# Feed-forward block: third column group of the down projection joins the seven-product scheme from the first hidden block, with block 0's operand sums split in two

A Trainium2 kernel in Tile, reviewed for correctness before it was run.

## The reference

~~~python
import math
import jax, jax.numpy as jnp
from jax import lax
import numpy as np
D_MODEL = 2048
BATCH = 1
SEQ = 256
DEPTH = 2
HEAD_DIM = 128
MIX_WIDTH = D_MODEL
ATTN_HEADS = (MIX_WIDTH // 2) // HEAD_DIM
ATTN_WIDTH = ATTN_HEADS * HEAD_DIM
GMLP_WIDTH = MIX_WIDTH - ATTN_WIDTH
GMLP_GROUPS = 8
GMLP_GROUP_DIM = GMLP_WIDTH // GMLP_GROUPS
CHUNK = 128
DILATED_BRANCHES = ((128, 1), (512, 4), (2048, 16))
ROPE_THETA = 10000.0
D_FF = 4 * D_MODEL
NORM_EPS = 1e-6
LN_EPS = 1e-5
IN_WIDTH = 3 * ATTN_WIDTH + 2 * GMLP_WIDTH
kernel_name = "hybrid_dilated_attn_gmlp_trunk"
def rms_norm(x, g):
    xf = x.astype(jnp.float32)
    y = xf * lax.rsqrt(jnp.mean(xf * xf, axis=-1, keepdims=True) + NORM_EPS)
    return (y * g.astype(jnp.float32)).astype(x.dtype)
def layer_norm(x, g, b):
    xf = x.astype(jnp.float32)
    mu = jnp.mean(xf, axis=-1, keepdims=True)
    xc = xf - mu
    var = jnp.mean(xc * xc, axis=-1, keepdims=True)
    y = xc * lax.rsqrt(var + LN_EPS) * g.astype(jnp.float32) + b.astype(jnp.float32)
    return y.astype(x.dtype)
def rotary(x, pos):
    half = HEAD_DIM // 2
    inv_freq = ROPE_THETA ** (-jnp.arange(half, dtype=jnp.float32) / half)
    ang = pos.astype(jnp.float32)[:, None] * inv_freq[None, :]
    cos = jnp.cos(ang)[None, :, None, :]
    sin = jnp.sin(ang)[None, :, None, :]
    xf = x.astype(jnp.float32)
    x1, x2 = xf[..., :half], xf[..., half:]
    return jnp.concatenate([x1 * cos - x2 * sin, x2 * cos + x1 * sin], axis=-1).astype(x.dtype)
def dilated_branch(q, k, v, window, dilation):
    B, S, H, Dh = q.shape
    blk = window // dilation
    span = dilation * blk
    s_pad = -(-S // span) * span
    nb = s_pad // span
    pad = ((0, 0), (0, s_pad - S), (0, 0), (0, 0))
    def blocks(t):
        return jnp.pad(t, pad).reshape(B, nb, blk, dilation, H, Dh)
    def with_prev(t):
        prev = jnp.concatenate([jnp.zeros_like(t[:, :1]), t[:, :-1]], axis=1)
        return jnp.concatenate([prev, t], axis=2)
    qb = blocks(q)
    kc = with_prev(blocks(k))
    vc = with_prev(blocks(v))
    scores = jnp.einsum('bnqrhd,bnkrhd->bnrhqk', qb, kc,
                        preferred_element_type=jnp.float32) * (Dh ** -0.5)
    qi = jnp.arange(blk)[:, None]
    kj = jnp.arange(2 * blk)[None, :]
    dist = qi - kj + blk
    key_idx = jnp.arange(nb)[:, None, None] * blk - blk + kj[None]
    valid = (dist >= 0)[None] & (dist <= blk)[None] & (key_idx >= 0)
    scores = jnp.where(valid[None, :, None, None], scores, -jnp.inf)
    m = jnp.max(scores, axis=-1, keepdims=True)
    p = jnp.exp(scores - m)
    l = jnp.sum(p, axis=-1, keepdims=True)
    o = jnp.einsum('bnrhqk,bnkrhd->bnqrhd', p / l, vc.astype(jnp.float32))
    lse = jnp.transpose((m + jnp.log(l))[..., 0], (0, 1, 4, 2, 3))
    o = o.reshape(B, s_pad, H, Dh)[:, :S]
    lse = lse.reshape(B, s_pad, H)[:, :S]
    return o, lse
def dilated_attention(q, k, v):
    outs, lses = [], []
    for window, dilation in DILATED_BRANCHES:
        o, lse = dilated_branch(q, k, v, window, dilation)
        outs.append(o)
        lses.append(lse)
    w = jax.nn.softmax(jnp.stack(lses, axis=0), axis=0)
    return jnp.einsum('nbsh,nbshd->bshd', w, jnp.stack(outs, axis=0))
def chunked_gmlp(u, v, ln_g, ln_b, w_s, b_s):
    B, S, _ = u.shape
    nc = S // CHUNK
    v = layer_norm(v.reshape(B, S, GMLP_GROUPS, GMLP_GROUP_DIM), ln_g, ln_b)
    v = v.reshape(B, nc, CHUNK, GMLP_GROUPS, GMLP_GROUP_DIM)
    causal = jnp.tril(jnp.ones((CHUNK, CHUNK), dtype=w_s.dtype))
    sp = jnp.einsum('gts,bcsgd->bctgd', w_s * causal[None], v) \
        + jnp.transpose(b_s)[None, None, :, :, None]
    out = u.reshape(B, nc, CHUNK, GMLP_GROUPS, GMLP_GROUP_DIM) * sp
    return out.reshape(B, S, GMLP_WIDTH)
def setup_inputs(seed: int = 0) -> dict:
    key = jax.random.key(seed)
    ks = jax.random.split(key, 13)
    f32 = jnp.float32
    nrm = lambda k, shape, s: jax.random.normal(k, shape, f32) * s
    return {
        "x": nrm(ks[0], (BATCH, SEQ, D_MODEL), 1.0),
        "norm1_g": 1.0 + nrm(ks[1], (DEPTH, D_MODEL), 0.02),
        "w_in": nrm(ks[2], (DEPTH, D_MODEL, IN_WIDTH), D_MODEL ** -0.5),
        "gmlp_ln_g": 1.0 + nrm(ks[3], (DEPTH, GMLP_GROUPS, GMLP_GROUP_DIM), 0.02),
        "gmlp_ln_b": nrm(ks[4], (DEPTH, GMLP_GROUPS, GMLP_GROUP_DIM), 0.02),
        "w_spatial": nrm(ks[5], (DEPTH, GMLP_GROUPS, CHUNK, CHUNK), CHUNK ** -0.5),
        "b_spatial": 1.0 + nrm(ks[6], (DEPTH, GMLP_GROUPS, CHUNK), 0.1),
        "w_out": nrm(ks[7], (DEPTH, MIX_WIDTH, D_MODEL), MIX_WIDTH ** -0.5),
        "norm2_g": 1.0 + nrm(ks[8], (DEPTH, D_MODEL), 0.02),
        "w_up": nrm(ks[9], (DEPTH, D_MODEL, D_FF), D_MODEL ** -0.5),
        "w_down": nrm(ks[10], (DEPTH, D_FF, D_MODEL), D_FF ** -0.5),
        "final_g": 1.0 + nrm(ks[11], (D_MODEL,), 0.02),
    }
def reference(x, norm1_g, w_in, gmlp_ln_g, gmlp_ln_b, w_spatial, b_spatial,
              w_out, norm2_g, w_up, w_down, final_g):
    B, S, _ = x.shape
    pos = jnp.arange(S, dtype=jnp.int32)
    splits = [ATTN_WIDTH, 2 * ATTN_WIDTH, 3 * ATTN_WIDTH, 3 * ATTN_WIDTH + GMLP_WIDTH]
    for l in range(DEPTH):
        h = rms_norm(x, norm1_g[l])
        z = h @ w_in[l]
        q, k, v, gu, gv = jnp.split(z, splits, axis=-1)
        heads = (B, S, ATTN_HEADS, HEAD_DIM)
        q = rotary(q.reshape(heads), pos)
        k = rotary(k.reshape(heads), pos)
        attn = dilated_attention(q, k, v.reshape(heads)).reshape(B, S, ATTN_WIDTH)
        gm = chunked_gmlp(jax.nn.gelu(gu), jax.nn.gelu(gv), gmlp_ln_g[l], gmlp_ln_b[l],
                          w_spatial[l], b_spatial[l])
        mix = jnp.concatenate([attn.astype(x.dtype), gm.astype(x.dtype)], axis=-1)
        x = x + mix @ w_out[l]
        h2 = rms_norm(x, norm2_g[l])
        x = x + jnp.square(jax.nn.relu(h2 @ w_up[l])) @ w_down[l]
    return rms_norm(x, final_g)
_drawn_inputs = setup_inputs
def setup_inputs(seed=0):
    import zlib
    import numpy as np
    out = dict(_drawn_inputs(seed))
    spreads = {}
    factors = {'norm1_g': 3.218, 'gmlp_ln_g': 7.991, 'gmlp_ln_b': 8.0, 'final_g': 8.41, 'norm2_g': 8.0}
    for name, (base, spread) in spreads.items():
        noise = np.random.default_rng([zlib.crc32(name.encode()), seed]).standard_normal(out[name].shape)
        drawn = base * np.exp(spread * noise) if base else spread * noise
        out[name] = __import__('jax').numpy.asarray(drawn.astype(out[name].dtype))
    for name, factor in factors.items():
        out[name] = (out[name] * factor).astype(out[name].dtype)
    return out
~~~

## The kernel before

This version passed the check below.

Parts that the change does not touch are left out, as marked.

~~~python
import math
from contextlib import ExitStack
import concourse.bass as bass
import concourse.tile as tile
from concourse import mybir
from concourse._compat import with_exitstack
F32 = mybir.dt.float32
F32R = mybir.dt.float32r
I32 = mybir.dt.int32
AF = mybir.ActivationFunctionType
OP = mybir.AluOpType
AX = mybir.AxisListType
P = 128
D = 2048
S = 256
DEPTH = 2
KC = D // P
NH = 8
AW = NH * P
INW = 5 * AW
DFF = 4 * D
NORM_EPS = 1e-6
LN_EPS = 1e-5
SCALE = P ** -0.5
GC0 = math.sqrt(2.0 / math.pi)
GC1 = GC0 * 0.044715
MAGIC = float(0x5F3759DF)
BRANCHES = ((128, 1), (512, 4), (2048, 16))
NEG = -1.0e30
RAW_BUFS = 7
HI_BUFS = 6
LO_BUFS = 6
FRONT = ("cosR", "nr", "rv2", "rt2", "nhalf", "mx", "den")
BUDGET = 1.2
ORDER = {1: ((7, 10), (13, 14)), 6: ((12, 15), (2, 3), (7, 8)), 7: ((7, 10), (2, 3)), 8: ()}
FINAL = (7, 7, 6)
LAST = (4, 6, 8, 10, 0, 2, 12, 14)
USUAL = ((7, 9), (2, 3), (13, 14))
WARM = 11
HALVES = 5
BEHIND, BETWEEN = 3, 2
D_SCORES, D_NORM, D_TURN, D_VALUES = 2, 1, 3, 2
def constants():
    import numpy as np
    half = P // 2
    inv = (10000.0 ** (-np.arange(half, dtype=np.float64) / half)).astype(np.float32)
    ang = (np.arange(S, dtype=np.float32)[:, None] * inv[None, :]).astype(np.float64)
    cos, sin = np.cos(ang).T, np.sin(ang).T
    cos = np.concatenate([cos, cos], 0)
    sin = np.concatenate([-sin, sin], 0)
    d = P + np.arange(P)[:, None] - np.arange(2 * P)[None, :]
    n = np.zeros(d.shape)
    for window, dilation in BRANCHES:
        n += (d >= 0) & (d <= window) & (d % dilation == 0)
    mask = np.where(n > 0, np.log(np.maximum(n, 1)), NEG)
    tri = np.triu(np.ones((P, P)))
    return np.concatenate([cos, sin, mask, tri, np.eye(P)], 1).astype(np.float32)
@with_exitstack
def trunk(ctx: ExitStack, tc: tile.TileContext, layout, xT, consts, gains, w, b_sp, w_sp, out):
    nc = tc.nc
    ctx.enter_context(tc.manual_schedule())
    cp = ctx.enter_context(tc.tile_pool(name="cp", bufs=1))
    wp = ctx.enter_context(tc.tile_pool(name="wp", bufs=1))
    fp = ctx.enter_context(tc.tile_pool(name="fp", bufs=1))
    hp = ctx.enter_context(tc.tile_pool(name="hp", bufs=1))
    tp = ctx.enter_context(tc.tile_pool(name="tp", bufs=1))
    dp = ctx.enter_context(tc.tile_pool(name="dp", bufs=1, space=bass.MemoryType.DRAM))
    pacc = ctx.enter_context(tc.tile_pool(name="pacc", bufs=1, space=bass.MemoryType.PSUM))
    paux = ctx.enter_context(tc.tile_pool(name="paux", bufs=4, space=bass.MemoryType.PSUM))
    vec, act, pe = nc.vector, nc.scalar, nc.tensor
    ARENA = {}
    for tag, size, copies in (("spb", 1024, 1), ("wsp", 1024, 1), ("vt", 2048, 1), ("k", 512, 2), ("tmpA", 1024, 1),
                              ("q", 512, 1), ("p1", 512, 1), ("p0", 256, 1), ("pt", 384, 2), ("tmpB", 1024, 1)):
        ARENA[tag] = [sum(a[1] * a[2] for a in ARENA.values()), size, copies, 0]
    FIRST = 4096
    shared = [None]
    ar = tp.tile([P, sum(a[1] * a[2] for a in ARENA.values()) - FIRST], F32, name="ar")
    inner_flat = ar[:, 0:2048]
    inner = inner_flat.rearrange("p (k t) -> p k t", k=NH)
    stage, stage_one = ar[:, 2048:3840], ar[:, 3840:4096]
    rest_sums = ar[:, 4096:5120].rearrange("p (k t) -> p k t", k=4)
    def new_shared(dtype):
        shared[0] = tp.tile([P, FIRST], dtype, name="shared", tag="shared", bufs=1)
    def t32(name, shape, bufs=1, tag=None):
        if (tag or name) in ARENA:
            a = ARENA[tag or name]
            o = a[0] + a[3] % a[2] * a[1]
            a[3] += 1
            t = shared[0][:, o:o + math.prod(shape)] if o < FIRST else ar[:, o - FIRST:o - FIRST + math.prod(shape)]
            return t if len(shape) == 1 else t.rearrange("p (a b) -> p a b", a=shape[0])
        pool = fp if (tag or name) in FRONT else tp
        return pool.tile([P, *shape], F32, name=name, tag=tag or name, bufs=bufs)
    bank_at = [0]
    def acc_bank(i=None, of=4):
        if i is None:
            i = bank_at[0] = (bank_at[0] + 1) % of
        return pacc.tile([P, 512], F32, name=f"acc{i}", tag=f"acc{i}")
    def aux_bank():
        return paux.tile([P, 512], F32, name="aux", tag="aux")
    class Sub:
        loads, frees = True, 1
        def __init__(self, *spec):
            self.i = len(layout)
            self.kc, self.n = spec[-2:]
            layout.append(spec)
        def load(self, parts):
            self.raw = wp.tile([P, 1024], F32, name="raw", tag="raw", bufs=RAW_BUFS)
            m = 1024 // parts
            for j in range(parts):
                nc.sync.dma_start(self.raw[:, j * m:(j + 1) * m], w[self.i][:, j * m:(j + 1) * m])
        def high(self, parts, between=None):
            self.h = wp.tile([P, 1024], F32R, name="hi", tag="hi", bufs=HI_BUFS)
            self.hi = self.h.rearrange("p (k n) -> p k n", n=self.n)
            m = 1024 // parts
            for j in range(parts):
                if between and j:
                    between()
                act.activation(self.h[:, j * m:(j + 1) * m], self.raw[:, j * m:(j + 1) * m], AF.Copy)
        def low(self, parts, between=None):
            lo = wp.tile([P, 1024], F32R, name="lo", tag="lo", bufs=LO_BUFS)
            self.lo = lo.rearrange("p (k n) -> p k n", n=self.n)
            m = 1024 // parts
            for j in range(parts):
                r = slice(j * m, (j + 1) * m)
                if between and j:
                    between()
                vec.tensor_tensor(lo[:, r], self.raw[:, r], self.h[:, r].bitcast(F32), op=OP.subtract)
    class Top(Sub):
        def high(self, parts):
            h = wp.tile([P, 1024], F32R, name="hi", tag="hi", bufs=HI_BUFS)
            self.hi = h[:, 0:512].rearrange("p (k n) -> p k n", k=2)
            act.activation(self.hi, self.left(), AF.Copy)
        def low(self, parts):
            lo = wp.tile([P, 1024], F32R, name="lo", tag="lo", bufs=LO_BUFS)
# ... lines 135 to 143 left out
    class Sums(Sub):
        loads = False
        def __init__(self, top, bottom, second):
            self.top, self.bottom, self.second = top, bottom, second
            self.n = 512
        def high(self, parts):
            t, b = self.top, self.bottom
            self.raw = (b if self.second else t).raw
# ... lines 152 to 158 left out
    con = cp.tile([P, 1024], F32, name="con")
    cols = cp.tile([P, (2 * DEPTH + 1) * KC + 2 * DEPTH * NH], F32, name="cols")
    g_all = cols[:, 0:(2 * DEPTH + 1) * KC].rearrange("p (a b) -> p a b", b=KC)
    lnb = cols[:, (2 * DEPTH + 1) * KC:].rearrange("p (a b c) -> p a b c", a=DEPTH, b=2)
    cos, sin = con[:, 0:256], con[:, 256:512]
    mask, tri, ident = con[:, 512:768], con[:, 768:896], con[:, 896:1024]
    ones = cp.tile([P, P], F32, name="ones")
    x = cp.tile([P, KC, S], F32, name="x")
    hs = hp.tile([P, KC, 2, S], F32R, name="hs")
    warm = cp.tile([P, 2], F32, name="warm")
    queue, due, behind = [], [], []
    now = [0]
    def later(delay, cost, fn):
        queue.append((now[0] + delay, cost, fn))
    def soon(delay, fn):
# ... lines 174 to 178 left out
    def run_queue(budget):
        while queue and queue[0][0] <= now[0] and budget > 0:
            _, cost, fn = queue.pop(0)
            budget -= cost
# ... lines 183 to 191 left out
    class Norm:
# ... lines 193 to 206 left out
        def square(self, c, alone=False):
# ... lines 208 to 215 left out
            else:
                vec.tensor_tensor(self.acc[0], self.acc[0], sq, op=OP.add)
        def gain(self, c):
            for j in range(c, c + 2):
                act.activation(x[:, j, :], x[:, j, :], AF.Copy, scale=g_all[:, self.g, j:j + 1])
        def fold(self):
            a, = self.acc
            vec.tensor_tensor(a[:, 0, :], a[:, 0, :], a[:, 1, :], op=OP.add)
            self.folded = True
        def factor(self, root=None):
            ps = aux_bank()
            parts = [a[:, j, :] for a in self.acc for j in range(1 if self.folded else 2)]
            for n, a in enumerate(parts):
                for tt in range(2):
                    pe.matmul(ps[:, tt:tt + 1], lhsT=a[:, tt * P:(tt + 1) * P], rhs=ones[:, 0:1],
                              start=(n == 0 and tt == 0), stop=(n == len(parts) - 1), skip_group_check=True)
            self.r = t32("nr", [2])
            rsqrt(vec, self.r, ps[:, 0:2], 1.0 / D, NORM_EPS, [2], root)
        def spread(self, copy=True):
# ... lines 235 to 241 left out
            act.activation(self.R, self.ps[:, 0:S], AF.Copy)
    def rsqrt(e, y, src, scale, eps, shape, root=None):
        tag = "x".join(map(str, shape))
        v = t32("rv", shape, tag=f"rv{tag}")
        t = t32("rt", shape, tag=f"rt{tag}")
        if root is not None:
            act.activation(y, src, AF.Sqrt, bias=root, scale=scale)
        vec.tensor_scalar(v, src, scale, eps, op0=OP.mult, op1=OP.add)
        if root is not None:
            vec.reciprocal(y, y)
        else:
            vec.tensor_scalar(t.bitcast(I32), v.bitcast(I32), 1, None, op0=OP.logical_shift_right)
            e.tensor_scalar(y.bitcast(I32), t.bitcast(I32), -1.0, MAGIC, op0=OP.mult, op1=OP.add)
        for _ in range(3 if root is None else 1):
            if e is vec:
                vec.scalar_tensor_tensor(t, y, -0.5, y, op0=OP.mult, op1=OP.mult)
                vec.tensor_tensor(t, t, v, op=OP.mult)
                vec.scalar_tensor_tensor(y, t, 1.5, y, op0=OP.add, op1=OP.mult)
                continue
            e.tensor_tensor(t, y, y, op=OP.mult)
            e.tensor_tensor(t, t, v, op=OP.mult)
            e.tensor_scalar(t, t, -0.5, 1.5, op0=OP.mult, op1=OP.add)
            e.tensor_tensor(y, y, t, op=OP.mult)
    steps = []
    left_over = []
    summed, sum_parts = [True], [None]
    def sums_ready():
        run_until(lambda: summed[0])
    def collect(fn, *args, **kw):
        n = len(steps)
        fn(*args, **kw)
        part = steps[n:]
        del steps[n:]
        return part
    def transposed(name, l, row0, nk, col0, ncols, moving, after, between=None, apart=False, of=4, cols=None):
        cols = cols or range(0, ncols, 256)
        order = [(c, k) for c in cols for k in range(0, nk, 4)]
        if between:
            h = nk // 8
            order[h:2 * h], order[2 * h:3 * h] = order[2 * h:3 * h], order[h:2 * h]
        accs = {}
        for n, (c, k0) in enumerate(order):
            if between and n == nk // 4:
                mark(between)
            wt = Sub(name, l, row0 + k0 * P, col0 + c, 4, 256)
            def mm(wt=wt, k0=k0, c=c):
                two = apart and c == cols[-1]
                if k0 == 0:
                    accs[c] = [acc_bank(of=of), acc_bank(of=of)] if two else acc_bank(of=of)
                ps = accs[c]
                for cb in range(2):
                    o = ps[cb][:, 0:S] if two else ps[:, cb * S:(cb + 1) * S]
                    for k in range(4):
                        xs = moving(k0 + k)
                        hi, lo = (t[:, k, cb * P:(cb + 1) * P] for t in (wt.hi, wt.lo))
                        first, last = k0 + k == 0 and (two or cb == 0), k0 + k == nk - 1
                        for j, (lhs, rhs) in enumerate(((hi, 0), (lo, 0), (hi, 1))):
                            if left_over and 3 * k + j == BETWEEN:
                                for call in left_over:
                                    call()
                                left_over.clear()
                            pe.matmul(o, lhsT=lhs, rhs=xs[:, rhs, :], start=(first and j == 0), stop=(last and j == 2),
                                      skip_group_check=True)
            steps.append((wt, mm, (lambda c=c: after(c, accs[c])) if k0 + 4 == nk else None))
    def fast(name, l, row0, col0, tiles, slots, fresh, last, done):
        o = []
        for p in range(2):
            top, bottom = (cls(name, l, row0 + (4 * h + 2 * p) * P, col0, 2, 512) for h, cls in enumerate((Top, Bottom)))
            upper, lower = Sums(top, bottom, False), Sums(top, bottom, True)
            def mm(p=p, top=top, bottom=bottom, upper=upper, lower=lower):
# ... lines 312 to 317 left out
                calls = []
                def product(n, a, lower_rows, tt, b, cols):
                    for k in range(2):
                        xh, xl = (a[:, 4 * lower_rows + 2 * p + k, i, tt * P:(tt + 1) * P] for i in range(2))
# ... lines 322 to 335 left out
    def natural(name, l, col0, ncols, after):
        for c in range(0, ncols, 512):
            acc = [None]
            for k0 in range(0, KC, 2):
                wt = Sub(name, l, k0 * P, col0 + c, 2, 512)
                def mm(wt=wt, k0=k0, acc=acc):
                    if k0 == 0:
                        acc[0] = [acc_bank(), acc_bank()]
                    for k in range(2):
                        for tt in range(2):
# ... lines 346 to 351 left out
                            pe.matmul(ps, lhsT=xl, rhs=hi, start=False, stop=(k0 + k == KC - 1))
                steps.append((wt, mm, (lambda c=c, acc=acc: after(c, acc[0])) if k0 + 2 == KC else None))
    def mark(fn):
        steps.append((None, fn, None))
    def from_hs(k):
        return hs[:, k, :, :]
    def from_tiles(tiles, n):
        return lambda k: tiles[k // n][0][:, k % n, :, :]
    def new_half(cell):
        cell[0] = tp.tile([P, NH, 2, S], F32R, name="half", tag="half", bufs=2)
    def gelu(z, u, then):
        act.activation(u, z, AF.Square)
        def inner():
            vec.scalar_tensor_tensor(u, u, GC0 / (4 * GC1), z, op0=OP.add, op1=OP.mult)
            act.activation(u, u, AF.Tanh, scale=8 * GC1)
            soon(1, outer)
        def outer():
            then(u, z)
        soon(1, inner)
    def pair(ps):
        return ps.rearrange("p (a b) -> p a b", a=2)
    def update(norm, c, ps, final, last):
        alone = last and final and c == KC - 2
        for j in range(2) if alone else [slice(0, 2)]:
            xj = x[:, c + j, :] if alone else x[:, c:c + 2, :]
            vec.tensor_tensor(xj, xj, ps[j][:, 0:S] if alone else pair(ps)[:, j, :], op=OP.add)
        if final:
            if not last:
# ... lines 380 to 383 left out
    def layer(l, n1, n2, n3, last):
        par = {}
        def start():
            if l == 0:
                nc.scalar.dma_start(con, consts)
            new_shared(F32)
            sb = t32("spb", [NH, P])
            nc.scalar.dma_start(sb, bass.AP(tensor=b_sp.tensor, offset=b_sp.offset + l * AW,
                                            ap=[[0, P], [P, NH], [1, P]]))
            ws = t32("wsp", [NH, P])
            nc.scalar.dma_start(ws, w_sp[l])
            par["spb"], par["wsp"] = sb, ws
            nc.gpsimd.tensor_tensor(ws, ws, tri[:, None, :].to_broadcast([P, NH, P]), op=OP.mult)
            par["vt"] = t32("vt", [2, AW])
            par["heads"] = par["normed"] = 0
        def shift():
            for i in range(2):
# ... lines 401 to 403 left out
                for g in range(4 * i, 4 * i + 4):
                    sb = par["spb"][:, g, :]
                    vec.scalar_tensor_tensor(sb, ps[:, (g - 4 * i) * P:(g - 4 * i + 1) * P], lnb[:, l, 1, g:g + 1], sb,
                                             op0=OP.mult, op1=OP.add)
        if l:
            mark(start)
# ... lines 410 to 412 left out
        def after_v(c, ps):
            if l == 0 and c == 0:
                soon(7, lambda: values_in(c, ps))
            else:
# ... lines 417 to 427 left out
        def after_qk(name, j, ps):
# ... lines 429 to 435 left out
            vec.tensor_tensor(sw, sw, n1.sin[:, None, :].to_broadcast([P, 2, S]), op=OP.mult)
            vec.tensor_tensor(o, o, sw, op=OP.add)
            qk[name] = o
            if name == "q":
                q, k = qk["q"], qk["k"]
                later(D_SCORES, 3.0, lambda: scores(j, q, k))
        def scores(j, q, k):
            if turned:
# ... lines 444 to 454 left out
            for n, (s, p, w) in enumerate(((s1, p1, S), (s0, p0, P))):
                vec.scalar_tensor_tensor(p, s[:, 0:2 * w].rearrange("p (a b) -> p a b", a=2), SCALE,
                                         mask[:, None, 2 * P - w:].to_broadcast([P, 2, w]), op0=OP.mult, op1=OP.add)
                vec.tensor_reduce(m[:, n, :], p, axis=AX.X, op=OP.max, negate=True)
                for h in range(2):
                    act.activation(p[:, h, :], p[:, h, :], AF.Exp, bias=m[:, n, h:h + 1],
                                   accum_out=den[:, n, h:h + 1])
            later(D_NORM, 1.5, lambda: normalise(j, p1, p0, den))
        def normalise(j, p1, p0, den):
            vec.reciprocal(den, den)
            for n, p in enumerate((p1, p0)):
                for h in range(2):
                    act.activation(p[:, h, :], p[:, h, :], AF.Copy, scale=den[:, n, h:h + 1])
            later(D_TURN, 0.5, lambda: turn(j, p1, p0))
        def turn(j, p1, p0):
            pts = []
            for h in range(2):
                ps = aux_bank()
                for n, src in enumerate((p0[:, h, :], p1[:, h, 0:P], p1[:, h, P:S])):
                    pe.transpose(ps[:, n * P:(n + 1) * P], src, ident)
                pt = t32("pt", [3 * P], bufs=2)
                act.activation(pt, ps[:, 0:3 * P], AF.Copy)
                pts.append(pt)
            turned.append((j, pts))
            if j == 3:
                later(D_VALUES, 1.0, lambda: values(*turned.pop()))
        def values(j, pts):
            ps = aux_bank()
# ... lines 483 to 492 left out
            par["heads"] += 1
        def to_half(t, c, src, wait=False):
            act.activation(t[:, c:c + 2, 0, :], src, AF.Copy)
            def low():
                vec.tensor_tensor(t[:, c:c + 2, 1, :], src, t[:, c:c + 2, 0, :].bitcast(F32), op=OP.subtract)
            if wait:
                behind.append((now[0] + 1, low))
            else:
                low()
        def after_gv(c, ps):
# ... lines 503 to 505 left out
            def then(u, z):
                run_until(lambda: par["heads"] == 4)
                if c == 0:
                    par["y"] = t32("gy", [2, AW], tag="vt")
                    par["mv"] = t32("mv", [2, NH, 2])
                vec.scalar_tensor_tensor(par["y"][:, :, c:c + 512], u, 1.0, z, op0=OP.add, op1=OP.mult)
                later(1, 1.5, lambda: stats(c // P))
            gelu(z, u, then)
        def stats(g0):
# ... lines 515 to 519 left out
            for tt in range(2):
                for g in range(4):
                    vec.bn_aggr(mv[:, tt, g0 + g, :], st[:, tt, g, :])
            later(0, 1.0, lambda: layer_norm(g0))
        def layer_norm(g0):
            y, mv = par["y"], par["mv"]
            r = t32("lr", [2, 4])
            rsqrt(nc.gpsimd, r, mv[:, :, g0:g0 + 4, 1], 1.0, LN_EPS, [2, 4])
            for g in range(4):
                for tt in range(2):
                    yg = y[:, tt, (g0 + g) * P:(g0 + g + 1) * P]
                    nc.gpsimd.tensor_scalar(yg, yg, mv[:, tt, g0 + g, 0:1], r[:, tt, g:g + 1],
                                            op0=OP.subtract, op1=OP.mult)
            par["normed"] += 4
        def spatial(g0):
            run_until(lambda: par["normed"] > g0)
            ps = aux_bank()
            for h in range(2):
                for c in range(2):
                    pe.matmul(ps[:, (2 * h + c) * P:(2 * h + c + 1) * P],
                              lhsT=par["y"][:, c, (g0 + h) * P:(g0 + h + 1) * P],
                              rhs=par["wsp"][:, g0 + h, :], start=(h == 0 and c == 0), stop=True, skip_group_check=True)
            return ps
        def after_gu(c, ps):
            z, u = t32("uz", [2, S], tag="tmpB"), t32("ug", [2, S], tag="tmpA")
            vec.scalar_tensor_tensor(z, pair(ps), 0.5, n1.R[:, None, :].to_broadcast([P, 2, S]), op0=OP.mult, op1=OP.mult)
            def then(u, z):
                ps = spatial(c // P)
                vec.scalar_tensor_tensor(u, u, 1.0, z, op0=OP.add, op1=OP.mult)
                soon(1, lambda: gate(c // P, u, ps))
            gelu(z, u, then)
        def gate(g0, u, ps):
            sp = t32("sp", [2, S], tag="cross", bufs=2)
            for h in range(2):
                g = g0 + h
                vec.scalar_tensor_tensor(sp[:, h, :].rearrange("p (a b) -> p a b", a=2),
                                         ps[:, h * S:(h + 1) * S].rearrange("p (a b) -> p a b", a=2),
                                         lnb[:, l, 0, g:g + 1],
                                         par["spb"][:, g, None, :].to_broadcast([P, 2, P]),
                                         op0=OP.mult, op1=OP.add)
            vec.tensor_tensor(u, u, sp, op=OP.mult)
            if mix_g[0] is None:
                new_half(mix_g)
            to_half(mix_g[0], g0, u)
        base = len(steps)
        natural("w_in", l, 2 * AW, AW, after_v)
        d = 0
        if l == 0:
            d = 9
            for i in range(KC // 4):
                hook(base + 6 + i, lambda i=i: (n1.square(4 * i), n1.square(4 * i + 2)))
            hook(base + 4, start)
        hook(base + d + 2, n1.fold)
        hook(base + d + 3, n1.factor)
        hook(base + d + 6, rope)
        hook(base + d + 8, shift)
        for j in range(4):
            transposed("w_in", l, 0, KC, AW + j * 256, 256, from_hs, lambda c, ps, j=j: after_qk("k", j, ps))
            transposed("w_in", l, 0, KC, j * 256, 256, from_hs, lambda c, ps, j=j: after_qk("q", j, ps))
        natural("w_in", l, 4 * AW, AW, after_gv)
        transposed("w_in", l, 0, KC, 3 * AW, AW, from_hs, after_gu)
        both = from_tiles([mix_a, mix_g], NH)
        transposed("w_out", l, 0, KC, 0, D, both, lambda c, ps: update(n2, c // P, ps, True, False), between=flush)
        hid = [[None] for _ in range(8)]
        def wide(t):
            return t[:, None, :].to_broadcast([P, 2, S])
        def squared():
            n2.spread()
            n2.r2, n2.R2 = t32("nr2", [2]), t32("nR2", [S])
            act.activation(n2.r2, n2.r, AF.Square)
            act.activation(n2.R2, n2.R, AF.Square)
        def after_down(e, c, ps):
            if e == 8:
                update(n3, c, ps, True, last)
            elif c < 12:
                vec.tensor_tensor(pair(ps), pair(ps), wide(n2.R2), op=OP.mult)
                update(n3, c, ps, False, last)
            elif e == 1:
                act.activation(rest_sums[:, c - 12:c - 10, :], pair(ps), AF.Copy)
            else:
                y = rest_sums[:, c - 12:c - 10, :]
                vec.tensor_tensor(y, y, pair(ps), op=OP.add)
        def rest_in(c):
            y = rest_sums[:, c - 12:c - 10, :]
            vec.tensor_tensor(y, y, wide(n2.R2), op=OP.mult)
            vec.tensor_tensor(x[:, c:c + 2, :], x[:, c:c + 2, :], y, op=OP.add)
        def after_up(e):
            def f(c, ps):
                if hid[e][0] is None:
                    new_half(hid[e])
                z = inner[:, c // P:c // P + 2, :]
                if e < 7:
                    act.activation(z, pair(ps), AF.Relu)
                else:
                    vec.scalar_tensor_tensor(z, pair(ps), 0.0, wide(n2.R), op0=OP.max, op1=OP.mult)
                act.activation(z, z, AF.Square)
                to_half(hid[e][0], c // P, z, True)
                if c == 768:
                    summed[0] = False
                    if e == 0:
                        new_shared(F32R)
                        sum_parts[0] = shared[0].rearrange("p (k h t) -> p k h t", k=NH, h=2)
                    later(1, 1.5, sums)
            return f
        def sums():
            a11, a12, a21, a22 = (inner[:, 4 * k:4 * k + 4, t * P:(t + 1) * P] for t in range(2) for k in range(2))
            vec.tensor_tensor(a22, a21, a22, op=OP.add)
            vec.tensor_tensor(a21, a11, a21, op=OP.subtract)
            vec.tensor_tensor(a11, a22, a11, op=OP.subtract)
            vec.tensor_tensor(a12, a12, a11, op=OP.subtract)
            def parts(k):
                to_half(sum_parts[0], k, inner[:, k:k + 2, :])
                summed[0] = k == 6
            for k in range(0, 8, 2):
                later(0, 0.6, lambda k=k: parts(k))
        def combine(place, c, banks, o=None):
            d1, d2, d3, d5, d7, d6, d4 = (place[:, 256 * n:256 * (n + 1)] for n in range(7))
            p1, p2, p3, p5, p7, p6, p4 = o or (d1, d2, d3, d5, d7, d6, d4)
            if o:
                act.activation(d1, p1, AF.Copy)
            vec.tensor_tensor(d2, d1, p2, op=OP.add)
            vec.tensor_tensor(d6, d1, p6, op=OP.add)
            vec.tensor_tensor(d7, d6, p7, op=OP.add)
            vec.tensor_tensor(d6, d6, p5, op=OP.add)
            vec.tensor_tensor(d3, d6, p3, op=OP.add)
            vec.tensor_tensor(d4, d7, d4, op=OP.subtract)
            if o:
                vec.tensor_tensor(d4, d4, p4, op=OP.subtract)
            vec.tensor_tensor(d7, d7, p5, op=OP.add)
            def scale():
                for tt, out in enumerate(((d2, d3), (d4, d7))):
                    for d in out:
                        act.activation(d, d, AF.Copy, scale=n2.r2[:, tt:tt + 1])
            soon(3, scale)
            wait = 6 if o else 7
            soon(wait, lambda: turn_back(c, d2, d4, banks[0]))
            soon(wait + (1 if o else 2), lambda: turn_back(c + 2, d3, d7, banks[1]))
        def turn_back(c, first, second, bank):
            ps = bank()
            for j in range(2):
                for tt, src in enumerate((first, second)):
                    o = j * S + tt * P
                    pe.transpose(ps[:, o:o + P], src[:, j * P:(j + 1) * P], ident)
            soon(1, lambda: update(n3, c, ps, False, last))
        def halves(bank):
            return [bank[:, 0:256], bank[:, 256:512]]
        held = []
        def sevenths():
            if not held:
                held.extend(h for _ in range(4) for h in halves(aux_bank()))
            return held[6:8]
        def slots_first():
            seventh = sevenths()[1]
            return held[0:6] + [seventh]
        def slots_other(g, banks):
            seventh = sevenths()[g - 1]
            banks[:] = [acc_bank(1 - bank_at[0]), acc_bank(2), acc_bank(3)]
            return [h for b in banks for h in halves(b)] + [seventh]
        far = [dp.tile([P, 256 if g == 0 else 7 * 256], F32, name=f"far{l}{g}") for g in range(3)]
        def put(e, g, r):
            src = stage[:, r] if g else stage_one
            nc.gpsimd.dma_start(far[g][:, r], src, **({} if e == max(g, 1) else {"accum_op": OP.add}))
        def seventh_out(e, o):
            act.activation(stage_one, o[6], AF.Copy)
            put(e, 0, slice(0, 256))
        def first_done(e):
            def f(o):
                if e < 7:
                    soon(5, lambda: seventh_out(e, o))
                else:
                    soon(10, lambda: nc.gpsimd.dma_start(stage[:, 1536:1792], far[0]))
                    soon(15, lambda: combine(stage, 0, [aux_bank] * 2, o))
                    for i, c in enumerate((12, 14)):
                        soon(17 + 2 * i, lambda c=c: rest_in(c))
            return f
        def other_done(e, g, banks):
            here = [lambda i=i: acc_bank(i) for i in (2, 3)]
            def rest(o):
                act.activation(stage[:, 1536:1792], o[6], AF.Copy)
                for i in range(4):
                    soon(2 * i, lambda r=slice(512 * i, min(512 * (i + 1), 1792)): move(r))
                if e == FINAL[g]:
                    soon(9, lambda: combine(stage, 4 * g, here))
            def move(r):
                if e < FINAL[g]:
                    put(e, g, r)
                else:
                    nc.gpsimd.dma_start(stage[:, r], far[g][:, r], accum_op=OP.add)
            def f(o):
                for i in range(3):
                    act.activation(stage[:, 512 * i:512 * (i + 1)], banks[i], AF.Copy)
                soon(5, lambda: rest(o))
            return f
        base = len(steps)
        for e in range(9):
            up, down, quick = [], [], []
            if e == 8:
                mark(lambda: bank_at.__setitem__(0, 1))
            if e < 8:
                up = collect(transposed, "w_up", l, 0, KC, e * 1024, 1024, from_hs, after_up(e), of=2)
            if e:
                w = 512 * len(ORDER.get(e, USUAL))
                hidden = [hid[e - 1]]
                down = collect(transposed, "w_down", l, (e - 1) * 1024, 8, w, D - w, from_tiles(hidden, NH),
                               lambda c, ps, e=e, w=w: after_down(e, (c + w) // P, ps),
                               apart=last and e == 8, of=2 if e < 8 else 4,
                               cols=None if e < 8 else [c * P for c in LAST])
                for g, at in enumerate(ORDER.get(e, USUAL)):
                    banks = []
                    quick += zip(at, collect(fast, "w_down", l, (e - 1) * 1024, 512 * g, hidden,
                                             (lambda g=g, banks=banks: slots_other(g, banks)) if g else slots_first,
                                             (0, 2, 4, 6) if g or e == 1 else (6,), range(7) if g or e == 7 else (6,),
                                             other_done(e, g, banks) if g else first_done(e)))
            quick = dict(quick)
            for i, one in enumerate(up + down):
                if i in quick:
                    steps.append(quick[i])
                steps.append(one)
        if last:
            hook(base + 4, lambda: act.activation(warm[:, 0:1], ones[:, 0:1], AF.Sqrt))
        hook(base, n2.fold)
        hook(base + 1, n2.factor)
        hook(base + 2, squared)
    hooks = {}
    def hook(i, fn):
        hooks.setdefault(i, []).append(fn)
    norms = [Norm(i) for i in range(2 * DEPTH + 1)]
    for l in range(DEPTH):
        layer(l, norms[2 * l], norms[2 * l + 1], norms[2 * l + 2], l == DEPTH - 1)
    subs = [u for wt, _, _ in steps if wt is not None for u in (wt if isinstance(wt, tuple) else (wt,))]
    n_load, n_high, n_low, n_raw = [0], [0], [0], [0]
    xv = xT.rearrange("(k p) t -> p k t", p=P)
    def load_more():
        while n_load[0] < len(subs):
            if not subs[n_load[0]].loads:
                n_load[0] += 1
                continue
            if n_raw[0] == RAW_BUFS:
                return
            c = 2 * n_load[0]
            if 0 < c < KC:
                nc.sync.dma_start(x[:, c:c + 2, :], xv[:, c:c + 2, :])
            subs[n_load[0]].load(2 if n_load[0] < HALVES else 1)
            n_load[0] += 1
            n_raw[0] += 1
    def high_to(n, parts=1):
        while n_high[0] < min(n, len(subs)):
            if not subs[n_high[0]].loads:
                low_to(n_high[0] - subs[n_high[0]].second)
            subs[n_high[0]].high(parts)
            n_high[0] += 1
    def low_to(n, parts=1):
        while n_low[0] < min(n, len(subs)):
            subs[n_low[0]].low(parts)
            n_raw[0] -= subs[n_low[0]].frees
            n_low[0] += 1
    nc.scalar.dma_start(x[:, 0:1, :], xv[:, 0:1, :])
    nc.scalar.dma_start(cols, gains)
    nc.scalar.dma_start(x[:, 1:2, :], xv[:, 1:2, :])
    vec.memset(ones, 1.0)
# ... lines 780 to 795 left out
    for n, (wt, mm, after) in enumerate(steps):
# ... lines 797 to 799 left out
        else:
            ahead = min(2 + max(done - 10, 0) // 2, LO_BUFS - 2)
            if done + 2 < KC // 2:
                norms[0].chunks(2 * done + 4)
            high_to(min(done + 2 + ahead, HALVES), 2)
# ... lines 805 to 810 left out
            mm()
            done += len(wt) if isinstance(wt, tuple) else 1
            if after is not None:
                after()
# ... lines 815 to 821 left out
    ov = out.rearrange("(k p) t -> p k t", p=P)
    for c, w in [(0, 1), (1, 1)] + [(c, 2) for c in range(2, KC, 2)]:
        r = slice(c, c + w)
        vec.tensor_tensor(x[:, r, :], x[:, r, :], n.ps[:, None, 0:S].to_broadcast([P, w, S]), op=OP.mult)
        nc.sync.dma_start(ov[:, r, :], x[:, r, :])
def kernel(x, norm1_g, w_in, gmlp_ln_g, gmlp_ln_b, w_spatial, b_spatial, w_out, norm2_g, w_up, w_down, final_g):
# ... lines 828 to 842 left out
    def dram(k, shape, kind="ExternalInput"):
        return nc.dram_tensor(k, shape, F32, kind=kind).ap()
    ap = {k: dram(k, v.shape) for k, v in arrays.items()}
    count = sum(a[k].size for k in ("w_in", "w_out", "w_up", "w_down")) // (P * 1024)
    layout = []
    with tile.TileContext(nc) as tc:
# ... lines 849 to 857 left out
~~~

## The change

The first down-projection pass (`e == 1`) now sends three 512-column groups through the seven-product scheme instead of two, so only columns 1536 to 2047 remain on the plain path. To have the operand sums ready earlier, hidden block 0 is produced in column order 0, 512, 256, 768, and half of its sums are formed as soon as columns 0 and 512 exist. The DRAM partial sums of all groups therefore start with a plain write at `e == 1` and accumulate afterwards. The count and position of the matmuls deferred into the next step are retuned as well.

~~~diff
--- before.py
+++ after.py
@@ -31,15 +31,15 @@
 HI_BUFS = 6
 LO_BUFS = 6
 FRONT = ("cosR", "nr", "rv2", "rt2", "nhalf", "mx", "den")
 BUDGET = 1.2
-ORDER = {1: ((7, 10), (13, 14)), 6: ((12, 15), (2, 3), (7, 8)), 7: ((7, 10), (2, 3)), 8: ()}
+ORDER = {1: ((9, 11), (5, 6), (13, 14)), 6: ((12, 15), (2, 3), (7, 8)), 7: ((7, 10), (2, 3)), 8: ()}
 FINAL = (7, 7, 6)
 LAST = (4, 6, 8, 10, 0, 2, 12, 14)
 USUAL = ((7, 9), (2, 3), (13, 14))
 WARM = 11
 HALVES = 5
-BEHIND, BETWEEN = 3, 2
+BEHIND, BETWEEN = 2, 1
 D_SCORES, D_NORM, D_TURN, D_VALUES = 2, 1, 3, 2
 def constants():
     import numpy as np
     half = P // 2
@@ -613,26 +613,29 @@
                 else:
                     vec.scalar_tensor_tensor(z, pair(ps), 0.0, wide(n2.R), op0=OP.max, op1=OP.mult)
                 act.activation(z, z, AF.Square)
                 to_half(hid[e][0], c // P, z, True)
+                if e == 0 and c == 512:
+                    new_shared(F32R)
+                    sum_parts[0] = shared[0].rearrange("p (k h t) -> p k h t", k=NH, h=2)
+                    later(1, 1.0, lambda: sums([0]))
                 if c == 768:
                     summed[0] = False
-                    if e == 0:
-                        new_shared(F32R)
-                        sum_parts[0] = shared[0].rearrange("p (k h t) -> p k h t", k=NH, h=2)
-                    later(1, 1.5, sums)
+                    later(1, 1.5, lambda: sums([0, 1] if e else [1]))
             return f
-        def sums():
-            a11, a12, a21, a22 = (inner[:, 4 * k:4 * k + 4, t * P:(t + 1) * P] for t in range(2) for k in range(2))
+        def sums(ps):
+            n, i = 2 * len(ps), 2 * ps[0]
+            a11, a12, a21, a22 = (inner[:, 4 * k + i:4 * k + i + n, t * P:(t + 1) * P] for t in range(2) for k in range(2))
             vec.tensor_tensor(a22, a21, a22, op=OP.add)
             vec.tensor_tensor(a21, a11, a21, op=OP.subtract)
             vec.tensor_tensor(a11, a22, a11, op=OP.subtract)
             vec.tensor_tensor(a12, a12, a11, op=OP.subtract)
             def parts(k):
                 to_half(sum_parts[0], k, inner[:, k:k + 2, :])
                 summed[0] = k == 6
             for k in range(0, 8, 2):
-                later(0, 0.6, lambda k=k: parts(k))
+                if k % 4 // 2 in ps:
+                    later(0, 0.6, lambda k=k: parts(k))
         def combine(place, c, banks, o=None):
             d1, d2, d3, d5, d7, d6, d4 = (place[:, 256 * n:256 * (n + 1)] for n in range(7))
             p1, p2, p3, p5, p7, p6, p4 = o or (d1, d2, d3, d5, d7, d6, d4)
             if o:
@@ -677,9 +680,9 @@
             return [h for b in banks for h in halves(b)] + [seventh]
         far = [dp.tile([P, 256 if g == 0 else 7 * 256], F32, name=f"far{l}{g}") for g in range(3)]
         def put(e, g, r):
             src = stage[:, r] if g else stage_one
-            nc.gpsimd.dma_start(far[g][:, r], src, **({} if e == max(g, 1) else {"accum_op": OP.add}))
+            nc.gpsimd.dma_start(far[g][:, r], src, **({} if e == 1 else {"accum_op": OP.add}))
         def seventh_out(e, o):
             act.activation(stage_one, o[6], AF.Copy)
             put(e, 0, slice(0, 256))
         def first_done(e):
@@ -715,9 +718,10 @@
             up, down, quick = [], [], []
             if e == 8:
                 mark(lambda: bank_at.__setitem__(0, 1))
             if e < 8:
-                up = collect(transposed, "w_up", l, 0, KC, e * 1024, 1024, from_hs, after_up(e), of=2)
+                up = collect(transposed, "w_up", l, 0, KC, e * 1024, 1024, from_hs, after_up(e), of=2,
+                             cols=None if e else (0, 512, 256, 768))
             if e:
                 w = 512 * len(ORDER.get(e, USUAL))
                 hidden = [hid[e - 1]]
                 down = collect(transposed, "w_down", l, (e - 1) * 1024, 8, w, D - w, from_tiles(hidden, NH),
~~~

## The check

The check is the build for the chip, then a run in the instruction-level simulator with its race detector on. The run must end, and the outputs must be finite and agree with the reference within bounds. The ways it can end:

A. it passes
B. a data race: two accesses to the same memory (SBUF, PSUM or DRAM) that nothing orders, a PSUM bank conflict among them
C. a semaphore race: a wait that different increments can meet, or an increment or clear that is not ordered with a wait and can change what the wait sees
D. deadlock or hang: instructions wait on each other for ever, whether the build finds the cycle, the simulator stops, or the run times out
E. NaN or inf turns up in an output or on the way
F. wrong values: finite, but they differ from the reference by more than the check allows
G. a read of memory that was never written or still holds another tile's data, or an access out of bounds
H. the build refuses the kernel: no space, an operand or instruction that the hardware rules do not allow, or a check of the builder such as low-precision accumulation
I. the chip stops the program with an error

## The review, before the run

**Seventh PSUM half (least trust).** `slots_first` gives group 0 `held[7]`, and `slots_other(2)` takes `sevenths()[1]`, the same half. At `e == 1` group 0 ends before step 11 and group 2 starts before step 13. Only two plain steps separate them, where `USUAL` has four. Group 2's first product there has a start flag and overwrites. `seventh_out` must therefore be emitted first, and it is queued with `soon(5)`.

The clock update is not shown. If every step counted 1, the copy would come after group 2's first half, and `far[0]` would be wrong. The old schedule, which passed, excludes that reading:
- At `e == 6`, group 2 ends before step 8. Its `combine` falls at +14, its turn-backs at +21 and +23, and its last update at +24 reads `acc3`.
- Group 1 of `e == 7` retakes `acc3` after 14 plain steps and three fast ones. With f = 1, its copies into `stage` would fall at +19, before the turn-backs at +21 and +23 read `stage`, so f is more than 1.
- This agrees with `done += len(wt)` and four weight parts per fast step.

With f = 4, the clock reads +4 after group 0's second half and +5 after step 11. The copy is emitted before step 13, and Tile orders ACT's read before PE's write.

**Other half of that bank.** Group 1's `held[6]` is complete after its second half before step 6, plus the deferred matmuls in step 6. `rest` copies it at +5, before group 0's start flag at step 9 clears that bank's written bits. No accumulation in the bank is open then.

**Accumulator banks.** Group 1 at (5, 6) lies inside column steps 4–7, and group 2 at (13, 14) inside 12–15. `1 - bank_at[0]` is therefore not retaken between their halves. The previous column's Relu was already emitted. Banks 0 to 2 are copied in `f` at once.

**`stage`.** Group 1's moves are due at +5, +7, +9 and +11. All are out by step 9, right after group 0's first half and well before group 2's `f`. Group 2 to the next pass's group 1 has the spacing of `USUAL`.

**`inner` and the sums.** After columns 0 and 512, blocks 0–1 and 4–5 are full. `sums([0])` touches exactly `inner[:, 0:2]` and `inner[:, 4:6]`. `sums([1])` touches 2–3 and 6–7. The `k % 4 // 2` filter selects parts 0, 4 and then 2, 6, so every part is formed once.

The delayed low half from `to_half(..., True)` is due at `now + 1`, and so is `sums`. Column 768 had this same relation before. Columns 256 and 768 write other blocks. The next pass writes blocks 0–1 only after four steps, and these already have their sums.

**`summed`.** `parts(0)` sets it False early, but no fast step runs during `e == 0`. The queue is first-in first-out, so `parts(6)` comes last and sets it True. The first fast step is at step 5 of `e == 1`.

**`shared`.** It is replaced at column 512. The previous tile's users (`spb`, `wsp`, `vt`) belong to attention and gating, which are closed out once the flush inside w_out has run.

**DRAM sums.** `e == 1` is now the first pass for all three groups, so the plain write is right. Under the old `max(g, 1)`, group 2 would have accumulated onto unwritten bytes and then restarted at `e == 2`. Tile tracks `far`.

**Coverage.** `w` is 1536 at `e == 1`, so the plain columns are c = 12 and 14. `rest_sums` is initialised there. Columns 8–11 get blocks 0–5 through group 2, block 6 at `e == 7` and block 7 at `e == 8`. Four weight tiles replace four, so `count` holds.

**`BEHIND` / `BETWEEN`.** Every fast step is followed by a plain step, which drains `left_over`. Index 1 is reached at k = 0. Fewer calls are deferred, and the matmuls around them use other banks.

**Aux banks.** `held` is now taken at step 5. Norm 2's factor and spread finish in the first steps of `e == 0`, so four slots are free.

**Numerics.** One more block goes through a scheme already used for the other blocks. The extra rounding is small.

Chances: A 86%, B 2%, C 1%, D 2%, E 1%, F 5%, G 2%, H 1%, I 0%.

Forecast: A

## The result

The version passed the check. It also gave the right result on a Trainium2 chip.

## An earlier try

An earlier version of this change gave wrong values:

~~~text
output 0 (1, 256, 2048): relative error 3.051e-01 (under 2e-2 is asked for); farthest at (0, 154, 70): -28.6569766998291 for 0.5116891860961914
~~~

From that version to this one:

~~~diff
--- before.py
+++ after.py
@@ -26,25 +26,25 @@
 GC1 = GC0 * 0.044715
 MAGIC = float(0x5F3759DF)
 BRANCHES = ((128, 1), (512, 4), (2048, 16))
 NEG = -1.0e30
 RAW_BUFS = 7
 HI_BUFS = 6
 LO_BUFS = 6
 FRONT = ("cosR", "nr", "rv2", "rt2", "nhalf", "mx", "den")
 BUDGET = 1.2
-ORDER = {1: ((10, 17), (7, 8), (13, 14)), 6: ((12, 15), (2, 3), (7, 8)), 7: ((7, 10), (2, 3)), 8: ()}
+ORDER = {1: ((9, 11), (5, 6), (13, 14)), 6: ((12, 15), (2, 3), (7, 8)), 7: ((7, 10), (2, 3)), 8: ()}
 FINAL = (7, 7, 6)
 LAST = (4, 6, 8, 10, 0, 2, 12, 14)
 USUAL = ((7, 9), (2, 3), (13, 14))
 WARM = 11
 HALVES = 5
-BEHIND, BETWEEN = 3, 2
+BEHIND, BETWEEN = 2, 1
 D_SCORES, D_NORM, D_TURN, D_VALUES = 2, 1, 3, 2
 def constants():
     import numpy as np
     half = P // 2
     inv = (10000.0 ** (-np.arange(half, dtype=np.float64) / half)).astype(np.float32)
     ang = (np.arange(S, dtype=np.float32)[:, None] * inv[None, :]).astype(np.float64)
     cos, sin = np.cos(ang).T, np.sin(ang).T
     cos = np.concatenate([cos, cos], 0)
     sin = np.concatenate([-sin, sin], 0)
@@ -608,36 +608,39 @@
                 if hid[e][0] is None:
                     new_half(hid[e])
                 z = inner[:, c // P:c // P + 2, :]
                 if e < 7:
                     act.activation(z, pair(ps), AF.Relu)
                 else:
                     vec.scalar_tensor_tensor(z, pair(ps), 0.0, wide(n2.R), op0=OP.max, op1=OP.mult)
                 act.activation(z, z, AF.Square)
                 to_half(hid[e][0], c // P, z, True)
+                if e == 0 and c == 512:
+                    new_shared(F32R)
+                    sum_parts[0] = shared[0].rearrange("p (k h t) -> p k h t", k=NH, h=2)
+                    later(1, 1.0, lambda: sums([0]))
                 if c == 768:
                     summed[0] = False
-                    if e == 0:
-                        new_shared(F32R)
-                        sum_parts[0] = shared[0].rearrange("p (k h t) -> p k h t", k=NH, h=2)
-                    later(1, 1.5, sums)
+                    later(1, 1.5, lambda: sums([0, 1] if e else [1]))
             return f
-        def sums():
-            a11, a12, a21, a22 = (inner[:, 4 * k:4 * k + 4, t * P:(t + 1) * P] for t in range(2) for k in range(2))
+        def sums(ps):
+            n, i = 2 * len(ps), 2 * ps[0]
+            a11, a12, a21, a22 = (inner[:, 4 * k + i:4 * k + i + n, t * P:(t + 1) * P] for t in range(2) for k in range(2))
             vec.tensor_tensor(a22, a21, a22, op=OP.add)
             vec.tensor_tensor(a21, a11, a21, op=OP.subtract)
             vec.tensor_tensor(a11, a22, a11, op=OP.subtract)
             vec.tensor_tensor(a12, a12, a11, op=OP.subtract)
             def parts(k):
                 to_half(sum_parts[0], k, inner[:, k:k + 2, :])
                 summed[0] = k == 6
             for k in range(0, 8, 2):
-                later(0, 0.6, lambda k=k: parts(k))
+                if k % 4 // 2 in ps:
+                    later(0, 0.6, lambda k=k: parts(k))
         def combine(place, c, banks, o=None):
             d1, d2, d3, d5, d7, d6, d4 = (place[:, 256 * n:256 * (n + 1)] for n in range(7))
             p1, p2, p3, p5, p7, p6, p4 = o or (d1, d2, d3, d5, d7, d6, d4)
             if o:
                 act.activation(d1, p1, AF.Copy)
             vec.tensor_tensor(d2, d1, p2, op=OP.add)
             vec.tensor_tensor(d6, d1, p6, op=OP.add)
             vec.tensor_tensor(d7, d6, p7, op=OP.add)
             vec.tensor_tensor(d6, d6, p5, op=OP.add)
@@ -710,19 +713,20 @@
                     act.activation(stage[:, 512 * i:512 * (i + 1)], banks[i], AF.Copy)
                 soon(5, lambda: rest(o))
             return f
         base = len(steps)
         for e in range(9):
             up, down, quick = [], [], []
             if e == 8:
                 mark(lambda: bank_at.__setitem__(0, 1))
             if e < 8:
-                up = collect(transposed, "w_up", l, 0, KC, e * 1024, 1024, from_hs, after_up(e), of=2)
+                up = collect(transposed, "w_up", l, 0, KC, e * 1024, 1024, from_hs, after_up(e), of=2,
+                             cols=None if e else (0, 512, 256, 768))
             if e:
                 w = 512 * len(ORDER.get(e, USUAL))
                 hidden = [hid[e - 1]]
                 down = collect(transposed, "w_down", l, (e - 1) * 1024, 8, w, D - w, from_tiles(hidden, NH),
                                lambda c, ps, e=e, w=w: after_down(e, (c + w) // P, ps),
                                apart=last and e == 8, of=2 if e < 8 else 4,
                                cols=None if e < 8 else [c * P for c in LAST])
                 for g, at in enumerate(ORDER.get(e, USUAL)):
                     banks = []
~~~

## Which parts matter

Each of these was run through the same check:

- the change without its part at lines 35 to 35 (from `ORDER = {1: ((7, 10), (13, 14)), 6: ((12, 15), (2, 3), (7, 8)), 7: ((7`) of the kernel before: produced NaN or inf ("NonfiniteError: far02_89 has 65536 nan elements, 100%")
- the change without its part at lines 41 to 41 (from `BEHIND, BETWEEN = 3, 2`) of the kernel before: passed the check
- the change without its part at lines 681 to 681 (from `nc.gpsimd.dma_start(far[g][:, r], src, **({} if e == max(g, 1) else {"`) of the kernel before: gave wrong values ("output 0 (1, 256, 2048): relative error 2.283e-01 (under 2e-2 is asked for); farthest at (0, 14, 1425): -10.147493362426758 for 3.830007791519165")

## Why

**First write of the DRAM sums.** `put` now writes plainly only when `e == 1` and accumulates in every later pass. This is right only if all three groups run in pass 1, and the new `ORDER[1]` has three entries. The runs show that the two lines need each other.

- Without the `ORDER` part, group 2 first reaches `put` at `e == 2` with `accum_op`, onto bytes never written. The tool reports "far02_89 has 65536 nan elements, 100%". The name `far{l}{g}` gives layer 0, group 2, and 128 × 512 = 65536 is one slice of `move`.
- With the old `max(g, 1)`, group 2 accumulates at `e == 1` and is overwritten by the plain write at `e == 2`, so block 0's share of columns 1024 to 1535 is lost. The run gave finite wrong values with error 2.283e-01, farthest at column 1425, which lies in that range. The overwrite would also remove the unwritten bytes from the sum, which fits a finite result.

**The shared PSUM half for the seventh product.** Groups 0 and 2 both use `held[7]`: `slots_first` takes `sevenths()[1]`, and `slots_other` takes `sevenths()[g - 1]`. Group 1 uses `held[6]`, in the same bank.

In pass 1 the fresh slots include 6, so each group's first product there starts anew. According to the Trainium skill's page "PSUM — Partial Sum Buffer", a start clears the written bits of the whole bank in the quadrants it writes. The groups' seventh products must therefore not be open together in that bank. The new positions, (5, 6), (9, 11) and (13, 14), are disjoint.

The earlier try had group 0 at (10, 17) and group 2 at (13, 14). Group 2 opened and closed inside group 0, on group 0's own half, so by that rule its start would overwrite group 0's first part of that product. The error was finite, 3.051e-01, farthest at column 70, which is one of group 0's columns.

That try also differed in the split of the sums, the column order and `BEHIND, BETWEEN`. No run moves the positions alone. The run with `BEHIND, BETWEEN` left out passed, so that part is not needed at the new positions.

**Copy before reuse.** `seventh_out` is queued with `soon(5)` after group 0's second half, and group 2 starts two plain steps later. This suffices if a fast step moves the clock by four after its callback has queued the copy, and if nothing holds a due copy back. The pass agrees with that, but the clock update is in lines left out. A later copy would send group 2's values to `far[0]` (not run).

**Split sums.** With `ps == [0]`, `sums` touches blocks 0–1 and 4–5, complete once columns 0 and 512 exist. With `[1]` it touches the rest. The filter `k % 4 // 2 in ps` forms parts 0 and 4, then 2 and 6, each once.

`summed[0] = k == 6` ends true because part 6 is last. Running `[1]` first would leave it false after part 4 (not run). The arithmetic is in place on `inner`, so the delayed low half of column 512 must come first. It is due at `now[0] + 1`, the same relation that column 768 had in the version that passed.

The order `(0, 512, 256, 768)` looks like a matter of timing. In the default order columns 0 and 512 would also both exist when the callback for 512 fires (not run).

**Not settled.** Most of `fast`, part of the queue loop and the uses of `BEHIND` are not printed. No run isolates the split sums, the column order or the margin of the `seventh_out` copy.

## On a chip

The version gave the right result on a Trainium2 chip, so the pass is confirmed there for the inputs used. That result does not show how much margin the schedule has. The Trainium skill's page "PSUM — Partial Sum Buffer" says that a wrong start flag gives wrong numbers and no error, so a changed schedule needs its values compared again.

## The review in hindsight

The forecast was right. The deciding step was to find that group 0 and group 2 share one PSUM half ("the same half") and to place their halves in step order. The earlier try, in which these two groups overlapped, points to this as a place where the schedule can break, though no run moves the positions alone.

The paragraph on the DRAM sums was also borne out. It said that under `max(g, 1)` group 2 "would have accumulated onto unwritten bytes and then restarted at `e == 2`", and the run with that part left out gave wrong values, farthest in a column of group 2. The review did not state the converse, that `e == 1` is wrong if group 2 is absent from `ORDER[1]`; that run gave NaN.

The value of four per fast step was inferred from the old passing schedule and from `done += len(wt)`, since the clock update is not printed. The review said that the update is not shown, and the value fits the result.

Two sentences cite no line for what they say. "Fewer calls are deferred" gives `BEHIND` a meaning that no printed line shows, though the run without that part passed. "Tile tracks `far`" could have cited `far = [dp.tile(`, which makes `far` a set of Tile's own tiles. Neither changed the forecast.

## What to carry to other kernels

When a group joins an accumulation at an earlier pass, check the schedule table and the "first write is plain" condition together: here leaving out the first gave NaN and leaving out the second gave wrong values. When groups that each begin with a start flag share a PSUM bank in the same quadrants, write their first and last positions as intervals, matmuls deferred into a later step included, and check that they are disjoint, because a start flag in one clears the written bits of the other in the quadrants it writes. When an accumulator is handed to the next group, count that the copy out is emitted before the next start, and check that something makes that start wait for the copy.
